# A change to a kernel

A Trainium2 kernel in Tile. Each change is traced through the code before it is run; then its result is given, and at the end why.

## The inputs

From the reference program:

~~~python
D_MODEL = 1024
BATCH = 1
SEQ = 256
DEPTH = 4
N_MIXERS = 3
N_RET_LAYERS = (DEPTH + 2) // 3
N_CONV_LAYERS = (DEPTH + 1) // 3
N_ATTN_LAYERS = DEPTH // 3
RET_QK_DIM = 256
RET_HEADS = D_MODEL // RET_QK_DIM
RET_V_DIM = 2 * RET_QK_DIM
RET_CHUNK = 128
RET_ROPE_BASE = 10000.0
RET_QK_WIDTH = RET_HEADS * RET_QK_DIM
RET_V_WIDTH = RET_HEADS * RET_V_DIM
RET_IN_WIDTH = 2 * RET_QK_WIDTH + 2 * RET_V_WIDTH
CONV_WIDTH = 31
CONV_PAD = (CONV_WIDTH - 1) // 2
ATTN_HEAD_DIM = 64
ATTN_HEADS = D_MODEL // ATTN_HEAD_DIM
DILATION_GROUPS = ((128, 1), (512, 4), (2048, 16))
N_ATTN_GROUPS = len(DILATION_GROUPS)
ATTN_IN_WIDTH = N_ATTN_GROUPS * 3 * ATTN_HEADS * ATTN_HEAD_DIM
ROPE_THETA = 500000.0
ROT_DIM = ATTN_HEAD_DIM // 4
FFN_HIDDEN = -(-8 * D_MODEL // (3 * 256)) * 256
RMS_EPS = 1e-6
LN_EPS = 1e-5
MASK_VALUE = -1e30
DEPTH_2 = 2
N_META = 16
EPS = 1e-6
A_HEADS = 4
A_WIDTH = D_MODEL
A_HEAD_DIM = A_WIDTH // A_HEADS
A_CHUNK = 64
B_WIDTH = D_MODEL
B_BLOCKS = 8
def setup_inputs(seed=0):
    out = dict(first_inputs(seed))
    for name, value in second_inputs(seed + 1).items():
        if name != "x":
            out[name + "_2"] = value
    return out
def setup_inputs(seed=0):
    import zlib
    import numpy as np
    out = dict(_drawn_inputs(seed))
    spreads = {}
    factors = {'mlstm_norm_2': 4.501,
     'lru_conv_b_2': 8.0,
     'lru_b_r_2': 200.0,
     'lru_b_i_2': 64.0,
     'c_lambda_2': 8.0,
     'c_subln_2': 20.739,
     'norm_mlp_2': 2.836,
     'lru_w_r_2': 3.277}
    for name, (base, spread) in spreads.items():
        noise = np.random.default_rng([zlib.crc32(name.encode()), seed]).standard_normal(out[name].shape)
        drawn = base * np.exp(spread * noise) if base else spread * noise
        out[name] = __import__('jax').numpy.asarray(drawn.astype(out[name].dtype))
    for name, factor in factors.items():
        out[name] = (out[name] * factor).astype(out[name].dtype)
    return out
~~~

## The kernel

This version passes the check below. Parts that the changes do not touch are left out, as marked.

~~~python
import math
from collections import deque
from contextlib import ExitStack, contextmanager
import numpy as np
import concourse.bacc as bacc
import concourse.bass as bass
import concourse.tile as tile
from concourse import mybir
from concourse.bass_utils import run_bass_kernel_spmd
F32 = mybir.dt.float32
F32R = mybir.dt.float32r
BF16 = mybir.dt.bfloat16
# ... lines 13 to 17 left out
S = 256
NM = 16
T2 = S + NM
FF = 2816
NU = FF // 128
EPS = 1e-6
# ... lines 24 to 45 left out
TOK1 = [(0, 128), (128, 128)]
TOK2 = [(0, 128), (128, 128), (256, 16)]
# ... lines 48 to 95 left out
class Times:
# ... lines 97 to 99 left out
    def span(ap):
        steps = [list(d) for d in ap.ap]
        o = ap.offset % steps[0][0] if steps[0][0] else ap.offset
        return o, o + sum((n - 1) * st for st, n in steps[1:] if st > 0) + 1
# ... lines 104 to 114 left out
class Engine:
# ... lines 116 to 120 left out
    def cost(self, name, out, ins, args):
# ... lines 122 to 127 left out
        if self.kind == "s":
# ... lines 129 to 131 left out
            if tab is not None and tab != self.table:
# ... lines 133 to 136 left out
    def __getattr__(self, name):
        f = getattr(self.engine, name)
        def call(*args, **kw):
# ... lines 140 to 144 left out
            ins = [x for x in ap if not any(x is o for o in outs)]
# ... lines 146 to 156 left out
class Kern:
    def __init__(self, nc, tc, ctx, ap, stop_after=None):
# ... lines 159 to 167 left out
        self.psp = P("ps", 1, space=PSUM)
# ... lines 169 to 184 left out
        self.feeder = None
# ... lines 186 to 194 left out
    def _advance(self, q):
        nc = self.nc
        while self.n_dma < self.nq // 2 and self.n_dma * 2 <= q + self.PD:
# ... lines 198 to 201 left out
        while self.n_split < self.nq and self.n_split <= q + self.PS:
# ... lines 203 to 209 left out
            if i % 2:
                self.raw.pop(i // 2)
            self.n_split += 1
    def blk(self, name, layer, r0, c0, n=1):
        q, pos = divmod(self.nblk, 8)
        assert pos + n <= 8
        if pos == 0:
            if self.nblk != self.hold:
                self._advance(q)
            self.q_hi.pop(q - 2, None)
            self.q_lo.pop(q - 2, None)
# ... lines 221 to 245 left out
    def w(self, *aps):
        return max([self.times.read(x.t if isinstance(x, Bank) else x) for x in aps]) + 0.05 - self.now
# ... lines 248 to 267 left out
    def bank(self):
        while not self.free:
# ... lines 270 to 275 left out
    def need(self, n, keep=None):
        while len(self.free) < n + (0 if self.idle else self.keep if keep is None else keep):
            yield 0.3
        yield max(self.bank_free.get(b, 0.0) for b in list(self.free)[:n]) - self.now
        while len(self.free) < n:
            yield 0.3
        return [self.bank() for _ in range(n)]
    def lock(self, name, most=1):
        while self.locks.get(name, 0) >= most:
# ... lines 285 to 288 left out
    def spawn(self, gen, after=0.0):
        item = [gen, self.now + after]
        self.bg.append(item)
        return item
# ... lines 293 to 308 left out
    def until(self, cond):
        n = 0
        while not cond():
# ... lines 312 to 320 left out
    def setup(self):
# ... lines 322 to 329 left out
        self.R = cp.tile([128, T2], F32, name="R")
# ... lines 331 to 383 left out
        self.ve.tensor_scalar(d, zc, 1.0, -2.0, ALU.mult, ALU.add)
        self.ve.reciprocal(d, d)
        self.ve.tensor_tensor(zc, zc, d, ALU.mult)
        p = self.log1p_series(zc, sh, "dl", 8)
        self.ve.tensor_tensor(ln, ln, p, ALU.subtract)
        self.ve.tensor_tensor(ln, ln, big, ALU.mult)
        self.lg = self.cp.tile(sh, F32, name="lg")
        self.ve.tensor_tensor(self.lg, p, ln, ALU.add)
    def decay_tables(self, j, dp):
        nc = self.nc
        for h in range(4):
            f = self.lg[:, 8 * j + h:8 * j + h + 1]
            b = self.lg[:, 8 * j + 4 + h:8 * j + 5 + h]
# ... lines 397 to 407 stand in the diff
                self.mm(ps[:n, tt:tt + 1], s[:, t0:t0 + n], self.onesD if w is None else w,
                        i == 0 and tt == 0, i == len(srcs) - 1)
    def rms_root(self, tiles, eps, ps):
        nc = self.nc
        nt = len(tiles)
        ms = self.small([128, 3], "ms")
        rs = self.small([128, 3], "rs")
        if nt == 3:
            self.gp.memset(ms[:, 2:3], 1.0)
            self.ve.tensor_scalar(ms[:, 0:2], ps[:, 0:2], eps, None, ALU.add)
            self.ve.tensor_scalar(ms[:NM, 2:3], ps[:NM, 2:3], eps, None, ALU.add)
        else:
            self.ve.tensor_scalar(ms[:, 0:2], ps[:, 0:2], eps, None, ALU.add)
        self.gp.tensor_tensor(rs[:, :nt], ms[:, :nt], self.half[:, :nt], ALU.pow)
        return ms, rs
    def bcast(self, rs, tiles, ps, o=0):
        for tt, (t0, n) in enumerate(tiles):
            self.mm(ps[:, o + t0:o + t0 + n], rs[:n, tt:tt + 1].to_broadcast([n, 128]), self.ident[:n, :n],
                    tt == 0, True)
    def prenorm_chunk(self, c, src, gain, T, perm):
        nc = self.nc
        view = (lambda a: a.rearrange("p (j i a) -> p j i a", j=4, i=4)) if perm else (lambda a: a)
        h, l = view(self.xh[:, c, :T]), view(self.xl[:, c, :T])
        g = self.vec(gain, c)
        self.ve.tensor_scalar(h, src, g, None, ALU.mult)
        if perm:
            for j in range(4):
                self.ve.scalar_tensor_tensor(out=l[:, j], in0=src[:, j], scalar=g, in1=h[:, j].bitcast(F32),
                                               op0=ALU.mult, op1=ALU.subtract)
        else:
            self.ve.scalar_tensor_tensor(out=l, in0=src, scalar=g, in1=h.bitcast(F32),
                                           op0=ALU.mult, op1=ALU.subtract)
        if c == 0:
            self.acc = self.bk.tile([128, T2], F32, name="acc", tag="acc")
            self.sc.activation(view(self.acc[:, :T]), src, AF.Square)
        else:
            sq = self.bk.tile([128, T2], F32, name="sq", tag="sq", bufs=2)
# ... lines 445 to 463 stand in the diff
    def xk(self, k, T):
        return self.xh[:, k, :T], self.xl[:, k, :T]
    def xtok(self, k, t0, n):
        return self.xh[:, k, t0:t0 + n], self.xl[:, k, t0:t0 + n]
    def view1(self, c, perm):
        v = self.X[:, c, NM:]
        return v.rearrange("p (a i j) -> p j i a", i=4, j=4) if perm else v
    def kouter(self, T, outs, key, afterk):
        for k in range(KD):
            self.feed(2)
            if k == 0:
                ws = []
                xh, xl = self.xk(0, T)
                for n, (b, o, first) in enumerate(outs):
                    w = self.blk(*key(0, n))
                    ws.append(w)
                    self.mm(b[:, o:o + T], w[0], xh, first, False)
                    self.mm(b[:, o:o + T], w[1], xh, False, False)
                for n, (b, o, first) in enumerate(outs):
                    self.mm(b[:, o:o + T], ws[n][0], xl, False, False)
            else:
                for n, (b, o, first) in enumerate(outs):
                    self.mmB(b[:, o:o + T], self.blk(*key(k, n)), self.xk(k, T), False, k == KD - 1)
    def splitp(self, src, T=T2):
        hh = self.hidp.tile([128, T], F32R, name="hh", tag="hh")
        hl = self.hidp.tile([128, T], F32R, name="hl", tag="hl")
        self.ve.tensor_copy(hh, src)
        self.ve.tensor_tensor(hl, src, hh.bitcast(F32), ALU.subtract)
        return hh, hl
# ... lines 493 to 515 left out
    def post_chunk(self, c):
# ... lines 517 to 525 left out
        if self.p_bias is None:
# ... lines 527 to 530 left out
        acc = self.p_acc
        if c0 == 0:
            self.p_acc = sq
        elif c0 == 2:
            self.gp.tensor_tensor(acc, acc, sq, ALU.add)
        elif c0 == 4:
            self.ve.tensor_tensor(acc, acc, sq, ALU.add)
            self.ve.tensor_tensor(acc[:, 0], acc[:, 0], acc[:, 1], ALU.add)
        elif c0 == 6:
            self.ve.tensor_tensor(acc[:, 0], acc[:, 0], sq[:, 0], ALU.add)
        else:
            self.p_srcs = [acc[:, 0], sq[:, 0]]
# ... lines 543 to 551 left out
    def post_copy(self, c0, n, m, on_vector):
        nc = self.nc
        for j in range(n):
            g = self.vec(self.p_gain, c0 + j)
            dst, src = self.mt[:, c0 + j], m[:, j]
            bias = None if self.p_bias is None else self.bg_out[:, c0 + j:c0 + j + 1]
            if j >= n - on_vector:
                if bias is None:
# ... lines 560 to 562 left out
            elif bias is None:
# ... lines 564 to 566 left out
    def boundary(self, perm, gain2, perm2=False, full=False):
        nc = self.nc
        T = T2 if full else S
        self.drain()
        ps = self.bank()
        self.rms_stat(self.p_srcs, TOK1, ps)
        self.warm(self.WARM[0])
        _, rs = self.rms_root(TOK1, EPS, ps)
        self.bcast(rs, TOK1, ps)
        self.warm(self.WARM[1])
        def scale(c):
            tmp = self.bk1.tile([128, S], F32, name="ptmp", tag="ptmp", bufs=3)
            self.ve.tensor_tensor(tmp, self.mt[:, c], ps[:, :S], ALU.mult)
# ... lines 580 to 582 left out
        def feed():
            scale(0)
            for c in range(KD):
# ... lines 586 to 588 left out
                self.prenorm_chunk(c, src, gain2, T, perm2)
                if c == 0:
                    scale(1)
                if c == KD - 1:
                    self.rel(ps)
                yield
        self.feeder = feed()
# ... lines 596 to 598 left out
    def feed(self, n=1):
        for _ in range(n):
            if self.feeder is not None and next(self.feeder, True):
                self.feeder = None
# ... lines 603 to 611 left out
        if i < 3:
            self.boundary(False, f"n{i + 1}0", perm2=(i + 1) % 3 == 2)
        else:
            self.boundary(False, "mix0", full=True)
    def retention(self, i, j):
        nc = self.nc
        st = {}
        rcs = self.const("rcs").rearrange("p (a t) -> p a t", a=2)
        self.Dm = self.w1.tile([128, 4, 2, S], F32, name="Dm")
        dp = self.wk.tile([128, 2, 2, S], F32, name="dp", tag="vg0")
        nc.sync.dma_start(out=dp, in_=self.ap["c_dp"].rearrange("p (a m t) -> p a m t", a=2, m=2))
        rt = self.w1.tile([128, 2, S], F32, name="rt", tag="rt")
        def w_qk(k, h, w, c):
# ... lines 625 to 631 stand in the diff
        for a in range(2):
            self.ve.tensor_tensor(rt[:, a], rcs[:, a], self.R[:, :S], ALU.mult)
        rs = self.rs
        def rope(h, w, b):
            p = b[:, :2 * S].rearrange("p (a t) -> p a t", a=2)
            t1 = self.w1.tile([128, 2, S], F32, name="t1", tag="t1")
            t2 = self.w1.tile([128, 2, S], F32, name="t2", tag="t2")
            for a, t in ((0, t1), (1, t2)):
                self.ve.tensor_tensor(t, p, rt[:, a:a + 1].to_broadcast([128, 2, S]), ALU.mult)
            self.rel(b)
            o = self.wk.tile([128, 2, S], F32, name="qk", tag=f"qk{w}")
            self.ve.tensor_tensor(o[:, 0], t1[:, 0], t2[:, 1], ALU.subtract)
            self.ve.tensor_tensor(o[:, 1], t1[:, 1], t2[:, 0], ALU.add)
            st[h, w] = o
# ... lines 646 to 652 left out
                rope(h, w, p)
        def project_vg(h):
            for w in range(2):
                o = self.wk.tile([128, 2, 512], F32, name="vg", tag=f"vg{w}")
                p = [self.bank() for _ in range(2)]
                for k in range(KD):
                    b = self.blk("ret_w_in", j, k * 128, 2048 + w * 2048 + h * 512, 4)
                    for tt, (t0, n) in enumerate(TOK1):
                        self.mmA(p[tt], b, self.xtok(k, t0, n), k == 0, k == KD - 1)
                for tt in range(2):
                    self.sc.activation(o[:, tt], p[tt].t, AF.Silu if w else AF.Copy, scale=rs[:, tt:tt + 1])
                    self.rel(p[tt])
                st[h, 2 + w] = o
# ... lines 666 to 703 stand in the diff
                tp, = yield from self.need(1)
                for c in range(2):
                    for nt in range(2):
                        self.tr(tp[:, c * S + nt * 128:c * S + nt * 128 + 128],
                                y[:, nt, (2 * half + c) * 128:(2 * half + c) * 128 + 128], self.ident)
# ... lines 709 to 731 stand in the diff
        for k in range(12):
            self.until(lambda: k in yk)
            for c in range(KD):
                self.out_mm(c, self.blk("ret_w_out", j, k * 128, c * 128), yk[k], k == 0, False)
            used[0] += 1
        self.until(lambda: 15 in yk)
        self.post_begin(f"n{i}1", 4)
        for c in range(KD):
            for k in range(12, 16):
                self.out_mm(c, self.blk("ret_w_out", j, k * 128, c * 128), yk[k], False, k == 15)
            self.post_chunk(c)
    def ffn(self, i):
        nc = self.nc
        hid = {}
        def evac(u, b):
            yield from self.wait_R()
            yield from self.lock("evac", 3)
            t = self.wk.tile([128, 2, S], F32, name="t1", tag="t1", bufs=3)
# ... lines 750 to 758 stand in the diff
            self.unlock("evac")
# ... lines 760 to 766 stand in the diff
            self.spawn(evac(u, B[u]))
        def unit(u):
            p = self.bank()
            for g in range(2):
                for k in range(KD):
                    self.mmB(p[:, g * S:(g + 1) * S], self.blk(*w_in(k, u, g)), self.xk(k, S), k == 0, k == KD - 1)
            self.spawn(evac(u, p))
        def out(u, c, last=False):
            self.out_mm(c, self.blk("ffn_w_out", i, u * 128, c * 128), hid[u], u == 0, last)
        nout = 0
        unit(4)
        self.out_alloc()
        for u in range(5, NU):
# ... lines 780 to 785 left out
        while nout < NU - 3:
# ... lines 787 to 797 left out
    def conv(self, i, j):
# ... lines 799 to 809 left out
        def evac(c, b):
# ... lines 811 to 814 left out
            self.ve.tensor_tensor(t, pv, self.R[:, None, :S].to_broadcast([128, 2, S]), ALU.mult)
            self.rel(b)
            sg = self.wk.tile([128, S], F32, name="sg", tag="sg")
            self.sc.activation(sg, t[:, 1], AF.Sigmoid, bias=self.vec("cb_in", 8 + c))
            yield 1.0
            self.ve.scalar_tensor_tensor(out=U[:, c, 15:15 + S], in0=t[:, 0], scalar=self.vec("cb_in", c), in1=sg,
# ... lines 821 to 825 left out
        def taps(c):
# ... lines 827 to 833 left out
            acc = self.wk.tile([128, S], F32, name="cacc", tag="cacc", bufs=3)
# ... lines 835 to 839 left out
            for n in range(max(len(pe), n_dv)):
                if 1 <= n < len(pe):
                    self.mm(b[:, :S], dg.pop(pe[n - 1]), U[:, c, pe[n - 1]:pe[n - 1] + S], n == 1, False)
# ... lines 843 to 852 left out
                if n < len(po):
                    k = po[n]
                    if n == 0:
                        self.sc.activation(acc, U[:, c, k:k + S], AF.Copy, scale=w(k))
                    else:
                        pr = self.wk.tile([128, S], F32, name="cpr", tag="cpr", bufs=3)
                        self.sc.activation(pr, U[:, c, k:k + S], AF.Copy, scale=w(k))
                        self.gp.tensor_tensor(acc, acc, pr, ALU.add)
                yield 0.45
            self.mm(b[:, :S], dg.pop(pe[-1]), U[:, c, pe[-1]:pe[-1] + S], False, True)
# ... lines 863 to 865 left out
            self.ve.tensor_tensor(cv[:, c], cv[:, c], acc, ALU.add)
            done.add(c)
        def stats():
            while not {0, 1} <= done:
                yield 0.5
            b, = yield from self.need(1)
            self.rms_stat([cv[:, 0], cv[:, 1]], TOK1, b, self.ones256)
# ... lines 873 to 875 left out
            self.bcast(mu, TOK1, b)
# ... lines 877 to 882 left out
            for c in range(KD):
                while c not in done:
# ... lines 885 to 897 left out
            self.rms_stat([a1, cv[:, KD - 1]], TOK1, b)
            yield 0.1
            self.rms_stat([a2, sq], TOK1, Shift(b, 2))
            m = self.small([128, 4], "lnm")
            self.ve.tensor_copy(m, b[:, :4])
            q = self.small([128, 2], "lnq")
            self.ve.tensor_tensor(q, m[:, 0:2], m[:, 0:2], ALU.mult)
            self.ve.scalar_tensor_tensor(out=q, in0=m[:, 2:4], scalar=LN_EPS, in1=q, op0=ALU.add, op1=ALU.subtract)
            rs = self.small([128, 2], "lnr")
            self.gp.tensor_tensor(rs, q, self.half[:, :2], ALU.pow)
            nm = self.small([128, 2], "lnn")
            self.ve.scalar_tensor_tensor(out=nm, in0=m[:, 0:2], scalar=-1.0, in1=rs, op0=ALU.mult, op1=ALU.mult)
            yield 1.2
            self.bcast(rs, TOK1, b)
            self.bcast(nm, TOK1, b, S)
            ln["b"] = b
# ... lines 914 to 920 stand in the diff
            self.spawn(evac(c, B[c]))
        self.spawn(stats())
        for c in range(4, KD):
            p = self.bank()
            for g in range(2):
                for k in range(KD):
                    self.mmB(p[:, g * S:(g + 1) * S], self.blk(*w_in(k, c, g)), self.xk(k, S), k == 0, k == KD - 1)
            self.spawn(evac(c, p))
        self.drain()
        b = ln["b"]
        yk = []
        self.out_alloc()
        self.post_begin(f"n{i}1", 3, "cb_out")
        def act(c):
# ... lines 935 to 937 left out
            s = self.wk.tile([128, S], F32, name="sg", tag="sg")
# ... lines 939 to 948 left out
        self.rel(b)
        for c in range(KD):
            for k in range(5, KD):
                self.out_mm(c, self.blk("conv_w_out", j, k * 128, c * 128), yk[k], False, k == KD - 1)
            self.post_chunk(c)
    def attention(self, i, j):
        nc = self.nc
        W = 1024
        def col(g, w, c):
            return g * 3 * W + w * W + c
        def vtile(b):
            return self.wk.tile([128, 2, 3, 512], F32, name="av", tag="av", bufs=2)
        acs = self.const("acs").rearrange("p (a t) -> p a t", a=2)
# ... lines 962 to 968 stand in the diff
                w = self.blk("attn_w_in", j, k * 128, col(g, 2, 0), 4)
                for tt, (t0, n) in enumerate(TOK1):
                    self.mmA(B[g, tt], w, self.xtok(k, t0, n), k == 0, k == KD - 1)
        self.until(lambda: self.Rok)
        rs = self.rs
        qt = self.w1.tile([128, 2, S], F32, name="qt", tag="rt")
        kt = acs
        for g in range(3):
            for tt in range(2):
                self.sc.activation(v[0][:, tt, g], B[g, tt].t, AF.Copy, scale=rs[:, tt:tt + 1])
                self.rel(B[g, tt])
        self.ve.tensor_tensor(kt, acs, self.R[:, None, :S].to_broadcast([128, 2, S]), ALU.mult)
        self.ve.tensor_scalar(qt, kt, -0.125, None, ALU.mult)
        st = {}
        def project_v(b):
            v[b] = vtile(b)
            for g in range(3):
                p = [self.bank() for _ in range(2)]
                for k in range(KD):
                    w = self.blk("attn_w_in", j, k * 128, col(g, 2, 512 * b), 4)
                    for tt, (t0, n) in enumerate(TOK1):
                        self.mmA(p[tt], w, self.xtok(k, t0, n), k == 0, k == KD - 1)
                for tt in range(2):
                    self.sc.activation(v[b][:, tt, g], p[tt].t, AF.Copy, scale=rs[:, tt:tt + 1])
                    self.rel(p[tt])
        def project_qk(c):
            for g in range(3):
# ... lines 996 to 1003 left out
                self.ve.stream_shuffle(sh.rearrange("p a t -> p (a t)"), p[:, :2 * S], SHUF)
                for w, tab in ((0, qt), (1, kt)):
                    self.ve.tensor_tensor(o[:, w], p[:, w * S:(w + 1) * S], tab[:, 0], ALU.mult)
                self.rel(p)
                for w, tab in ((0, qt), (1, kt)):
                    self.ve.tensor_tensor(sh[:, w], sh[:, w], tab[:, 1], ALU.mult)
                self.ve.tensor_tensor(o, o, sh, ALU.add)
                st[c, g] = o
        yk = {}
        def core(c):
            qk = [st.pop((c, g)) for g in range(3)]
            vb = v[c // 4]
            pts = {}
# ... lines 1017 to 1083 stand in the diff
        self.out_alloc()
        for k in range(KD - 2):
            self.until(lambda: k in yk)
            for c in range(KD):
                self.out_mm(c, self.blk("attn_w_out", j, k * 128, c * 128), yk[k], k == 0, False)
        self.post_begin(f"n{i}1", 2)
        for c in range(KD):
            for k in (KD - 2, KD - 1):
                self.until(lambda: k in yk)
                self.out_mm(c, self.blk("attn_w_out", j, k * 128, c * 128), yk[k], False, k == KD - 1)
            self.post_chunk(c)
    def res_add(self, c, p, gain=None):
        nc = self.nc
        self.ve.tensor_tensor(self.X[:, c], self.X[:, c], p[:, :T2], ALU.add)
        self.rel(p)
        if gain is not None:
            self.prenorm_chunk(c, self.X[:, c], gain, T2, False)
    def ab_setup(self):
        nc = self.nc
        lam = self.vec("lam", 0, 8)
        sp = self.softplus_tail(lam, [128, 8], "la")
# ... lines 1105 to 1107 left out
        self.ve.tensor_tensor(spl, sp, mx, ALU.add)
# ... lines 1109 to 1122 left out
        self.ve.tensor_tensor(self.nlam, dots[:, 1:2], dots[:, 0:1], ALU.subtract)
        self.ve.tensor_scalar(self.nlam, self.nlam, -LAMBDA_INIT, None, ALU.add)
        self.sub2 = self.cp.tile([128, 1], F32, name="sub2")
        self.ve.tensor_scalar(self.sub2, self.vec("subln", 0), 1.0 - LAMBDA_INIT, None, ALU.mult)
    def ab(self):
        nc = self.nc
        wr = self.w1.tile([128, 16, 128], F32, name="wr")
        nc.sync.dma_start(out=wr, in_=self.ap["lru_w"])
        tri = self.const("tri")
        st, yk, G = {}, {}, {}
        def col(w, h, c):
            return w * 1024 + h * 256 + c * 128
        def w_in(k, c0):
# ... lines 1136 to 1142 stand in the diff
            w, h, c = n
            t = self.wk.tile([128, T2], F32, name="pq", tag=f"p{w}{c}")
            self.sc.copy(t, p[:, :T2])
            self.rel(p)
            st[n] = t
        def project(n):
            p = self.bank()
            for k in range(KD):
                self.mmB(p[:, :T2], self.blk(*w_in(k, col(*n))), self.xk(k, T2), k == 0, k == KD - 1)
            keep(n, p)
        gs = self.w1.tile([128, T2], F32, name="gs")
        self.sc.copy(gs[:8], B["g"][:8, :T2])
        self.rel(B["g"])
# ... lines 1156 to 1159 left out
        def gate_chain():
            yield from self.wait_R()
            rs, ms = self.rs, self.ms
            self.ve.tensor_scalar(kr, rs, 1.0 / 16, None, ALU.mult)
            self.ve.tensor_scalar(hr, rs, 0.5, None, ALU.mult)
            ri = self.w1.tile([128, 3], F32, name="ri")
            self.ve.tensor_tensor(ri, ms, rs, ALU.mult)
            G.update(rs=rs)
            p, = yield from self.need(1)
            for tt, (t0, n) in enumerate(TOK2):
# ... lines 1170 to 1173 left out
            for tt, (t0, n) in enumerate(TOK2):
                self.ve.scalar_tensor_tensor(out=gf[:n, tt], in0=p[:n, 8 * tt:8 * tt + 8], scalar=rs[:n, tt:tt + 1],
# ... lines 1176 to 1179 left out
            sp = self.softplus_tail(f, [128, 3, 4], "gs")
            lf = self.w1.tile([128, 3, 4], F32, name="glf")
            self.ve.tensor_scalar(lf, f, 0.0, None, ALU.min)
            self.ve.tensor_tensor(lf, lf, sp, ALU.subtract)
            yield 4.5
            p, = yield from self.need(1)
            for tt, (t0, n) in enumerate(TOK2):
                for a in range(tt + 1):
                    na = TOK2[a][1]
# ... lines 1189 to 1193 left out
            for tt, (t0, n) in enumerate(TOK2):
# ... lines 1195 to 1200 left out
            for tt, (t0, n) in enumerate(TOK2):
# ... lines 1202 to 1210 left out
            for tt, (t0, n) in enumerate(TOK2):
# ... lines 1212 to 1215 left out
            for tt, (t0, n) in enumerate(TOK2):
# ... lines 1217 to 1225 left out
        def core(h):
            while "em" not in G or (3, h, 1) not in st:
                yield 0.5
            yield from self.lock("core")
            rs = G["rs"]
            q = [st.pop((0, h, c)) for c in range(2)]
            k = [st.pop((1, h, c)) for c in range(2)]
# ... lines 1233 to 1251 left out
            A = self.wk.tile([128, 432], F32, name="A", tag="pn", bufs=1)
# ... lines 1253 to 1258 left out
            sg = self.w1.tile([128, 3, 256], F32, name="osg", tag="osg")
            self.gp.memset(vt[:, :, 256:258], 1.0)
            for w, dst in ((2, vt), (3, sg)):
                src = [st.pop((w, h, c)) for c in range(2)]
                for tt, (t0, n) in enumerate(TOK2):
# ... lines 1264 to 1266 left out
                    self.sc.activation(dst[:n, tt, :256], p[:n, :256], AF.Copy if w == 2 else AF.Tanh,
                                         scale=(rs if w == 2 else hr)[:n, tt:tt + 1])
                    self.rel(p)
                    yield 0.2
            ss = self.small([128, 3], "mss")
            dn = self.small([128, 3], "mdn")
            self.gp.memset(ss, 1.0)
# ... lines 1274 to 1276 left out
            for tt, (t0, n) in enumerate(TOK2):
                num, = yield from self.need(1)
                for a in range(tt + 1):
                    na, o0 = TOK2[a][1], seg[a][4] + t0 - seg[a][2]
                    self.mm(num[:n, :258], A[:na, o0:o0 + n], vt[:na, a], a == 0, a == tt)
                yield 0.1
                self.ve.scalar_tensor_tensor(out=wv[:n, tt], in0=sg[:n, tt], scalar=1.0, in1=num[:n, :256],
# ... lines 1284 to 1286 left out
                self.sc.activation(sg[:n, tt], wv[:n, tt], AF.Square, accum_out=ss[:n, tt:tt + 1])
# ... lines 1288 to 1290 left out
            rr = self.small([128, 3], "rr3")
            self.ve.scalar_tensor_tensor(out=ss, in0=ss, scalar=1.0 / 256, in1=dn, op0=ALU.mult, op1=ALU.add)
            self.gp.tensor_tensor(rr, ss, self.half, ALU.pow)
            yield 1.2
            for tt, (t0, n) in enumerate(TOK2):
                self.ve.tensor_scalar(wv[:n, tt], wv[:n, tt], rr[:n, tt:tt + 1], None, ALU.mult)
            yield 0.6
            for c in range(2):
                tp, = yield from self.need(1)
                for tt, (t0, n) in enumerate(TOK2):
                    self.tr(tp[:, t0:t0 + n], wv[:n, tt, c * 128:c * 128 + 128], self.ident[:n, :n])
                hh = self.hidp.tile([128, T2], F32R, name="hh", tag="hh")
                hl = self.hidp.tile([128, T2], F32R, name="hl", tag="hl")
                mn = self.vec("mnorm", 2 * h + c)
                self.sc.activation(hh, tp[:, :T2], AF.Copy, scale=mn)
                yield 0.4
                self.ve.scalar_tensor_tensor(out=hl, in0=tp[:, :T2], scalar=mn, in1=hh.bitcast(F32),
                                               op0=ALU.mult, op1=ALU.subtract)
                self.rel(tp)
                yk[2 * h + c] = (hh, hl)
            self.unlock("core")
# ... lines 1312 to 1317 left out
        def rec(c, p):
# ... lines 1319 to 1321 left out
            self.ve.tensor_tensor(xb[:, 3:3 + T2], p[:, :T2], self.R, ALU.mult)
# ... lines 1323 to 1345 left out
        def gate(c, p):
            g = self.wk.tile([128, T2], F32, name="gx", tag="gx", bufs=LRU_B)
            self.ve.tensor_tensor(g, p[:, :T2], self.R, ALU.mult)
            self.rel(p)
            lru.setdefault(c, {}).update(g=g)
        def rec_fin(cs):
            while not all("xc" in lru.get(c, {}) and "g" in lru[c] for c in cs):
# ... lines 1353 to 1360 left out
            for c in cs:
                d = lru.pop(c)
# ... lines 1363 to 1372 left out
        self.spawn(gate_chain())
        self.until(lambda: self.Rok)
        def head(h):
# ... lines 1376 to 1378 left out
            self.spawn(core(h), 0.5)
        def recs(cs):
            for c in cs:
                self.spawn(rec(c, raw(0, c)))
                gate(c, raw(1024, c))
            self.spawn(rec_fin(cs))
# ... lines 1385 to 1395 left out
    def out2(self, name, order, ops, early, gain, layer=0):
# ... lines 1397 to 1400 left out
        acc = [self.bank() for c in range(na)]
        for k in order[:early]:
            self.until(lambda: k in ops)
            for c in range(na):
                self.mmB(acc[c][:, :T2], w(k, c), ops[k], k == first, False)
        for c in range(KD):
            p, ks = (acc[c], order[early:]) if c < na else (self.bank(), order)
            for k in ks:
                self.until(lambda: k in ops)
                self.mmB(p[:, :T2], w(k, c), ops[k], k == first, k == order[-1])
            self.res_add(c, p, gain)
    def mlp(self, l, gain):
        nc = self.nc
        hid = {}
        def evac(u, p):
            yield from self.wait_R()
            yield from self.lock("evac", 2)
            t = self.wk.tile([128, T2], F32, name="hf2", tag="xb")
# ... lines 1419 to 1426 stand in the diff
            return "mlp_w1_2", l, k * 128, u * 128
        def unit(u):
            p = self.bank()
            for k in range(KD):
# ... lines 1431 to 1437 stand in the diff
        for u in range(6, 18):
            unit(u)
        self.out2("mlp_w2_2", list(range(16)), hid, 0, None, l)
        for u in range(18, 32):
            unit(u)
        self.out2("mlp_w2_2", list(range(16, 32)), hid, 14, gain, l)
    def diff(self):
        nc = self.nc
        st, yk = {}, {}
        def w_in(k, n):
            return "c_w_in_2", 0, k * 128, n[0] * 1024 + n[1] * 128
        ccs = self.const("ccs").rearrange("p (a t) -> p a t", a=2)
# ... lines 1450 to 1456 stand in the diff
        qt = self.w1.tile([128, 2, T2], F32, name="cqt", tag="cqt")
        kt = self.w1.tile([128, 2, T2], F32, name="ckt", tag="ckt")
        self.ve.tensor_tensor(kt, ccs, self.R[:, None, :].to_broadcast([128, 2, T2]), ALU.mult)
        self.ve.tensor_scalar(qt, kt, -0.125, None, ALU.mult)
        idb = self.w1.tile([128, 128], BF16, name="idb")
        mkb = self.w1.tile([128, 128], BF16, name="mkb")
        self.ve.tensor_copy(idb, self.ident)
        self.ve.tensor_copy(mkb, cmask)
        def keep(n, p):
            w, h = n
            t = self.wk.tile([128, T2], F32, name="cq", tag=f"p{w}", bufs=3)
            if w == 2:
                self.sc.copy(t, p[:, :T2])
# ... lines 1470 to 1479 left out
            st[n] = t
# ... lines 1481 to 1486 left out
        def core(h):
            yield from self.lock("soft")
            q, k = st.pop((0, h)), st.pop((1, h))
            pd, E, rds = [], {}, {}
            for tts in ((0, 1), (2,)):
                sp = yield from self.need(2)
                at = {}
                for tt in tts:
                    t0, n = TOK2[tt]
                    nk, o = t0 + n, t0 if tt < 2 else 0
                    for a in range(2):
                        r = slice(64 * a, 64 * a + 64)
                        s = at[tt, a] = sp[a][:n, o:o + nk]
                        self.mm(s, q[r, t0:nk], k[r, :nk], True, False)
                    for a in range(2):
                        self.mm(sp[a][:n, o + t0:o + nk], idb[:n, :n], mkb[:n, :n], False, True)
                yield 0.2
                for tt in tts:
                    t0, n = TOK2[tt]
# ... lines 1506 to 1508 left out
                    for a in range(2):
                        self.ve.tensor_reduce(out=mn[:n, a:a + 1], in_=at[tt, a], op=ALU.min,
                                                axis=mybir.AxisListType.X)
                    for a in range(2):
                        s = self.wk.tile([128, T2], F32, name="cs", tag=f"cs{a}", bufs=3)
                        self.sc.activation(s[:n, :nk], at[tt, a], AF.Exp, scale=-1.0, bias=mn[:n, a:a + 1],
# ... lines 1515 to 1518 left out
                self.rel(*sp)
            yield 0.4
            for tt, (t0, n) in enumerate(TOK2):
# ... lines 1522 to 1533 left out
            while (2, h) not in st:
                yield 0.3
            v = st.pop((2, h))
            pv, = yield from self.need(1)
            for tt, (t0, n) in enumerate(TOK2):
                self.tr(pv[:n, tt * 128:tt * 128 + 128], v[:, t0:t0 + n], self.ident)
            vt = self.wk.tile([128, 3, 128], F32, name="cvt", tag="cvt")
            for tt, (t0, n) in enumerate(TOK2):
                self.sc.activation(vt[:n, tt], pv[:n, tt * 128:tt * 128 + 128], AF.Copy, scale=rs[:n, tt:tt + 1])
            self.rel(pv)
            yield 0.3
            pT = self.wk.tile([128, 432], F32, name="cpT", tag="as")
            tp, = yield from self.need(1)
            for a, (s0, na) in enumerate(TOK2):
                for tt in range(a, 3):
                    t0, n = TOK2[tt]
                    o0 = offs[a] + t0 - s0
                    self.tr(tp[:na, o0:o0 + n], pd[tt][:n, s0:s0 + na], self.ident[:n, :n])
            self.sc.copy(pT[:, :416], tp[:, :416])
            self.sc.copy(pT[:16, 416:], tp[:16, 416:432])
            self.rel(tp)
            yield 1.0
            ss = self.small([128, 3], "mss")
            self.gp.memset(ss, 1.0)
            op, = yield from self.need(1)
            for tt, (t0, n) in enumerate(TOK2):
                for a in range(tt + 1):
                    s0, na = TOK2[a]
                    o0 = offs[a] + t0 - s0
                    self.mm(op[:n, tt * 128:tt * 128 + 128], pT[:na, o0:o0 + n], vt[:na, a], a == 0, a == tt)
            for tt, (t0, n) in enumerate(TOK2):
                junk = self.w1.tile([128, 512], F32, name="junk", tag="junk")
                self.sc.activation(junk[:n, :128], op[:n, tt * 128:tt * 128 + 128], AF.Square,
                                     accum_out=ss[:n, tt:tt + 1])
            yield 0.8
            rr = self.small([128, 3], "rr3")
            self.ve.tensor_scalar(ss, ss, 1.0 / 128, EPS, ALU.mult, ALU.add)
            self.gp.tensor_tensor(rr, ss, self.half, ALU.pow)
            yield 1.2
            y = self.wk.tile([128, 3, 128], F32, name="cy", tag="cy")
            for tt, (t0, n) in enumerate(TOK2):
                self.sc.activation(y[:n, tt], op[:n, tt * 128:tt * 128 + 128], AF.Copy, scale=rr[:n, tt:tt + 1])
            self.rel(op)
            yield 0.8
            tp, = yield from self.need(1)
            for tt, (t0, n) in enumerate(TOK2):
                self.tr(tp[:, t0:t0 + n], y[:n, tt], self.ident[:n, :n])
            hh = self.hidp.tile([128, T2], F32R, name="hh", tag="hh")
            hl = self.hidp.tile([128, T2], F32R, name="hl", tag="hl")
            self.sc.activation(hh, tp[:, :T2], AF.Copy, scale=self.sub2)
            yield 0.4
            self.ve.scalar_tensor_tensor(out=hl, in0=tp[:, :T2], scalar=self.sub2, in1=hh.bitcast(F32),
                                           op0=ALU.mult, op1=ALU.subtract)
            self.rel(tp)
            yk[h] = (hh, hl)
# ... lines 1589 to 1591 left out
        self.spawn(core(0), 1.0)
        self.spawn(core(1), 4.0)
        for h in range(2, KD):
            for w in range(3):
                project((w, h))
                if w == 1:
                    self.until(lambda: h - 2 in yk)
                    self.spawn(core(h), 1.0)
        self.out2("c_w_out_2", list(range(8)), yk, 7, "mlp1")
    def final(self):
        nc = self.nc
        acc = self.bk.tile([128, T2], F32, name="acc", tag="acc")
        for c in range(KD):
            if c == 0:
                self.sc.activation(acc[:, :S], self.X[:, c, NM:], AF.Square)
            else:
                sq = self.bk.tile([128, T2], F32, name="sq", tag="sq", bufs=2)
                self.sc.activation(sq[:, :S], self.X[:, c, NM:], AF.Square)
                if c < KD - 1:
                    self.gp.tensor_tensor(acc[:, :S], acc[:, :S], sq[:, :S], ALU.add)
        ps = self.bank()
        self.rms_stat([acc[:, :S], sq[:, :S]], TOK1, ps)
        _, rs = self.rms_root(TOK1, EPS, ps)
        self.bcast(rs, TOK1, ps)
        for c in range(0, KD, 2):
            o = self.wk.tile([128, 2, S], F32, name="fo", tag="t1", bufs=4)
            for a in range(2):
                self.ve.scalar_tensor_tensor(out=o[:, a], in0=self.X[:, c + a, NM:], scalar=self.vec("fin", c + a),
                                               in1=ps[:, :S], op0=ALU.mult, op1=ALU.mult)
# ... lines 1621 to 1661 left out
def pack(inputs):
    f = {k: np.asarray(v) for k, v in inputs.items()}
    c = {}
    chunks = lambda a: np.ascontiguousarray(a.reshape(-1, 128).T)
    xT = lambda a: np.ascontiguousarray(a.T.reshape(KD, 128, -1).transpose(1, 0, 2))
# ... lines 1667 to 1714 left out
def kernel(**inputs):
# ... lines 1716 to 1723 left out
    return np.ascontiguousarray(out.transpose(1, 0, 2).reshape(D, S).T).reshape(1, S, D)
~~~

## The check

Each version is built for the chip and then run in the instruction-level simulator with its race detector on. The run must end, and the outputs must be finite and agree with the reference within bounds. A version can fail by a data race, a semaphore race, a deadlock, NaN or inf, wrong values, a read of memory that it has not written, or a refusal by the build. The simulator fills memory that was never written with NaN and refuses most reads of bytes that still belong to an earlier tile. Tile gives a tile its slot at its first write; tiles of one tag take their slots in the order in which the code first writes them, while other ready work may be reordered; a deadlock over slots is found when the kernel is built.

## Change 1, to the kernel above

~~~diff
--- before.py
+++ after.py
@@ -397,11 +397,13 @@
             e = self.wk.tile([128, 128], F32, name="de", tag="de")
             self.ve.tensor_scalar(e, dp[:, 0, 0, 0:128], f, None, ALU.mult)
             self.ve.scalar_tensor_tensor(out=e, in0=dp[:, 1, 0, 0:128], scalar=b, in1=e, op0=ALU.mult, op1=ALU.add)
+            yield self.w(e)
             self.sc.activation(self.Dm[:, h, 0, 128:], dp[:, 0, 0, 128:], AF.Exp, scale=f)
             self.sc.activation(self.Dm[:, h, 1, 0:128], dp[:, 1, 1, 0:128], AF.Exp, scale=b)
             self.sc.activation(self.Dm[:, h, 0, 0:128], e, AF.Exp)
             self.sc.activation(self.Dm[:, h, 1, 128:], e, AF.Exp)
-            yield 1.0
+            self.tabs = h
+            yield self.w(self.Dm[:, h])
     def rms_stat(self, srcs, tiles, ps, w=None):
         for i, s in enumerate(srcs):
             for tt, (t0, n) in enumerate(tiles):
@@ -445,19 +447,24 @@
             self.sc.activation(view(sq[:, :T]), src, AF.Square)
             self.gp.tensor_tensor(self.acc[:, :T], self.acc[:, :T], sq[:, :T], ALU.add)
     def prenorm_finish(self, T, tiles):
+        while self.feeder is not None:
+            yield 0.3
+        yield self.w(self.acc[:, :T])
         ps, = yield from self.need(1, 0)
         self.rms_stat([self.acc[:, :T]], tiles, ps)
+        yield self.w(ps)
         ms, rs = self.rms_root(tiles, EPS, ps)
-        yield 2.6
+        yield self.w(rs)
         self.bcast(rs, tiles, ps)
+        yield self.w(ps)
         self.sc.copy(self.R[:, :T], ps[:, :T])
         self.rel(ps)
         self.ms, self.rs = ms, rs
-        yield 0.3
+        yield self.w(self.R[:, :T])
         self.Rok = True
-    def start_norm(self, T, tiles, after):
+    def start_norm(self, T, tiles):
         self.Rok = False
-        self.spawn(self.prenorm_finish(T, tiles), after)
+        self.spawn(self.prenorm_finish(T, tiles))
     def wait_R(self):
         while not self.Rok:
             yield 0.2
@@ -625,7 +632,7 @@
             return "ret_w_in", j, k * 128, w * 1024 + h * 256 + c * 128
         hw = [(h, w) for h in range(2) for w in range(2)]
         B = {n: self.bank() for n in hw}
-        self.start_norm(S, TOK1, 16.0)
+        self.start_norm(S, TOK1)
         self.kouter(S, [(B[n], c * S, c == 0) for n in hw for c in range(2)],
                     lambda k, m: w_qk(k, *hw[m // 2], m % 2), None)
         self.until(lambda: self.Rok)
@@ -666,38 +673,45 @@
         yk, used = {}, [0]
         def core(h):
             yield from self.lock("core")
+            while (h, 1) not in st:
+                yield 0.3
             q, k = st[h, 0], st[h, 1]
+            yield self.w(q, k)
             sp, = yield from self.need(1)
             for mt in range(2):
                 for c in range(2):
                     self.mm(sp[:, mt * S:(mt + 1) * S], k[:, c, mt * 128:(mt + 1) * 128], q[:, c], c == 0, c == 1)
             at = self.wk.tile([128, 2, S], F32, name="at", tag="at", bufs=1)
-            yield 0.2
+            while self.tabs < h:
+                yield 0.3
+            yield self.w(sp, self.Dm[:, h])
             self.ve.scalar_tensor_tensor(out=at, in0=sp[:, :2 * S].rearrange("p (a t) -> p a t", a=2),
-                                           scalar=1.0 / 16, in1=self.Dm[:, h], op0=ALU.mult, op1=ALU.mult)
+                                         scalar=1.0 / 16, in1=self.Dm[:, h], op0=ALU.mult, op1=ALU.mult)
             self.rel(sp)
-            yield 2.0
             while (h, 3) not in st:
-                yield 0.5
+                yield 0.3
             v, g = st[h, 2], st[h, 3]
             ss = self.small([128, 2], "ss")
             rr = self.small([128, 2], "rr")
             y = self.wk.tile([128, 2, 512], F32, name="y", tag="y", bufs=1)
+            yield self.w(at, v)
             op = yield from self.need(2)
             for nt in range(2):
                 o = op[nt]
                 for mt in range(2):
                     self.mm(o, at[:, mt, nt * 128:(nt + 1) * 128], v[:, mt], mt == 0, mt == 1)
+                yield self.w(o)
                 self.sc.activation(y[:, nt], o.t, AF.Square, accum_out=ss[:, nt:nt + 1])
-                yield 0.3
+            yield self.w(ss)
             self.ve.tensor_scalar(ss, ss, 1.0 / 512, EPS, ALU.mult, ALU.add)
             self.gp.tensor_tensor(rr, ss, self.half[:, :2], ALU.pow)
-            yield 1.2
+            yield self.w(rr, g)
             for nt in range(2):
                 self.ve.scalar_tensor_tensor(out=y[:, nt], in0=op[nt].t, scalar=rr[:, nt:nt + 1], in1=g[:, nt],
-                                               op0=ALU.mult, op1=ALU.mult)
+                                             op0=ALU.mult, op1=ALU.mult)
                 self.rel(op[nt])
-            yield 2.0
+                yield 0.3
+            yield self.w(y)
             for half in range(2):
                 while 4 * h + 2 * half + 2 > 12 + used[0]:
                     yield 0.3
@@ -709,23 +723,26 @@
                 for c in range(2):
                     hh = self.hidp.tile([128, S], F32R, name="hh", tag="hh")
                     hl = self.hidp.tile([128, S], F32R, name="hl", tag="hl")
+                    yield self.w(tp)
                     self.sc.copy(hh, tp[:, c * S:(c + 1) * S])
+                    yield self.w(hh)
                     self.ve.tensor_tensor(hl, tp[:, c * S:(c + 1) * S], hh.bitcast(F32), ALU.subtract)
                     yk[4 * h + 2 * half + c] = (hh, hl)
                 self.rel(tp)
-                yield 0.3
+                yield 0.1
             self.unlock("core")
         rope(0, 0, B[0, 0])
         rope(0, 1, B[0, 1])
+        self.tabs = -1
         tables = self.spawn(self.decay_tables(j, dp))
-        self.spawn(core(0), 6.0)
+        self.spawn(core(0))
         rope(1, 0, B[1, 0])
         rope(1, 1, B[1, 1])
         project_vg(0)
         for h in range(1, 4):
             if h >= 2:
                 project_qk(h)
-            self.spawn(core(h), 3.5)
+            self.spawn(core(h))
             self.until(lambda: tables not in self.bg)
             project_vg(h)
         self.out_alloc()
@@ -750,9 +767,10 @@
             pv = b[:, :2 * S].rearrange("p (a t) -> p a t", a=2)
             self.ve.tensor_tensor(t, pv, self.R[:, None, :S].to_broadcast([128, 2, S]), ALU.mult)
             self.rel(b)
+            yield self.w(t)
             sg = self.wk.tile([128, S], F32, name="sg", tag="sg", bufs=3)
             self.sc.activation(sg, t[:, 0], AF.Silu)
-            yield 1.0
+            yield self.w(sg)
             h = self.wk.tile([128, S], F32, name="hf", tag="hf", bufs=3)
             self.ve.tensor_tensor(h, sg, t[:, 1], ALU.mult)
             hid[u] = self.splitp(h, S)
@@ -760,7 +778,7 @@
         def w_in(k, u, g):
             return "ffn_w_in", i, k * 128, g * FF + u * 128
         B = [self.bank() for _ in range(4)]
-        self.start_norm(S, TOK1, 15.5)
+        self.start_norm(S, TOK1)
         self.kouter(S, [(B[u], g * S, g == 0) for u in range(4) for g in range(2)],
                     lambda k, m: w_in(k, m // 2, m % 2), None)
         for u in range(4):
@@ -914,7 +932,7 @@
         self.ones256 = self.cp.tile([128, 1], F32, name="ones256")
         self.ve.memset(self.ones256, 1.0 / 256)
         B = [self.bank() for _ in range(4)]
-        self.start_norm(S, TOK1, 15.5)
+        self.start_norm(S, TOK1)
         self.kouter(S, [(B[c], g * S, g == 0) for c in range(4) for g in range(2)],
                     lambda k, m: w_in(k, m // 2, m % 2), None)
         for c in range(4):
@@ -962,7 +980,7 @@
         amask = self.const("amask").rearrange("p (a k) -> p a k", a=2)
         v = {0: vtile(0)}
         B = {(g, tt): self.bank() for g in range(3) for tt in range(2)}
-        self.start_norm(S, TOK1, 20.0)
+        self.start_norm(S, TOK1)
         for k in range(KD):
             self.feed(2)
             for g in range(3):
@@ -1017,67 +1035,67 @@
             def scores(hh):
                 r = slice(64 * hh, 64 * hh + 64)
                 ss = []
+                yield self.w(*qk)
                 for q in range(2):
                     sp, = yield from self.need(1)
                     qs = slice(128 * q, 128 * q + 128)
                     self.mm(sp[:, 0:S], qk[0][r, 0, qs], qk[0][r, 1, :], True, True)
                     for g in (1, 2):
                         self.mm(sp[:, 128 + 128 * g:256 + 128 * g], qk[g][r, 0, qs], qk[g][r, 1, qs], True, True)
-                    yield 0.1
+                    yield self.w(sp)
                     s = self.wk.tile([128, 512], F32, name="as", tag="as")
                     mn = self.small([128, 1], "mn")
                     self.ve.tensor_tensor_reduce(out=s, in0=sp.t, in1=amask[:, q], scale=1.0, scalar=3e38,
                                                    op0=ALU.add, op1=ALU.min, accum_out=mn)
                     self.rel(sp)
                     den = self.small([128, 1], "den")
+                    yield self.w(s)
                     self.sc.activation(s, s, AF.Exp, scale=-1.0, bias=mn, accum_out=den)
                     ss.append((s, den))
-                    yield 0.4
-                yield 0.8
                 for q, (s, den) in enumerate(ss):
+                    yield self.w(s)
                     rd = self.small([128, 1], "rd")
                     self.ve.reciprocal(rd, den)
                     pn = self.wk.tile([128, 512], F32, name="pn", tag="pn", bufs=2)
                     self.ve.tensor_scalar(pn, s, rd, None, ALU.mult)
                     pts[hh, q] = pn
-                    yield 0.4
             def values(hh, op):
                 r = slice(64 * hh, 64 * hh + 64)
                 vc = (c % 4) * 128 + 64 * hh
                 pT = []
                 for q in range(2):
+                    pn = pts.pop((hh, q))
+                    yield self.w(pn)
                     tp, = yield from self.need(1)
-                    pn = pts.pop((hh, q))
                     for b in range(4):
                         self.tr(tp[:, b * 128:b * 128 + 128], pn[:, b * 128:b * 128 + 128], self.ident)
+                    yield self.w(tp)
                     pt = self.wk.tile([128, 4, 128], F32, name="pt", tag="pt")
                     self.sc.copy(pt, tp[:].rearrange("p (b t) -> p b t", b=4))
                     self.rel(tp)
                     pT.append(pt)
-                    yield 0.3
-                yield 0.6
                 for q in range(2):
+                    yield self.w(pT[q])
                     for b, (tt, g) in enumerate(((0, 0), (1, 0), (q, 1), (q, 2))):
                         self.mm(op[r, 128 * q:128 * q + 128], vb[:, tt, g, vc:vc + 64], pT[q][:, b], b == 0, b == 3)
-                    yield 0.1
             yield from self.lock("core")
             yield from scores(0)
-            yield 2.0
             op, = yield from self.need(1)
             yield from values(0, op)
             yield from scores(1)
-            yield 2.0
             yield from values(1, op)
+            yield self.w(op)
             hh_ = self.hidp.tile([128, S], F32R, name="hh", tag="hh")
             hl_ = self.hidp.tile([128, S], F32R, name="hl", tag="hl")
             self.sc.copy(hh_, op[:, :S])
+            yield self.w(hh_)
             self.ve.tensor_tensor(hl_, op[:, :S], hh_.bitcast(F32), ALU.subtract)
             self.rel(op)
             yk[c] = (hh_, hl_)
             self.unlock("core")
         for c in range(KD):
             project_qk(c)
-            self.spawn(core(c), 3.0)
+            self.spawn(core(c))
             if c == 2:
                 project_v(1)
             self.until(lambda: c - 1 < 0 or c - 1 in yk)
@@ -1136,7 +1154,7 @@
             return "ab_w_in_2", 0, k * 128, c0
         names = ["g", (0, 0, 0), (0, 0, 1), (1, 0, 0), (1, 0, 1), (2, 0, 0)]
         B = {n: self.bank() for n in names}
-        self.start_norm(T2, TOK2, 10.0)
+        self.start_norm(T2, TOK2)
         self.kouter(T2, [(B[n], 0, True) for n in names],
                     lambda k, m: ("gates", 0, k * 128, 0) if m == 0 else w_in(k, col(*names[m])), None)
         def keep(n, p):
@@ -1419,8 +1437,9 @@
             self.ve.scalar_tensor_tensor(out=t, in0=p[:, :T2], scalar=0.0, in1=self.R, op0=ALU.max, op1=ALU.mult)
             self.rel(p)
             s = self.wk.tile([128, T2], F32, name="hs2", tag="xc")
+            yield self.w(t)
             self.sc.activation(s, t, AF.Square)
-            yield 0.8
+            yield self.w(s)
             hid[u] = self.splitp(s)
             self.unlock("evac")
         def w1(k, u):
@@ -1431,7 +1450,7 @@
                 self.mmB(p[:, :T2], self.blk(*w1(k, u)), self.xk(k, T2), k == 0, k == KD - 1)
             self.spawn(evac(u, p))
         B = [self.bank() for _ in range(6)]
-        self.start_norm(T2, TOK2, 10.0)
+        self.start_norm(T2, TOK2)
         self.kouter(T2, [(B[u], 0, True) for u in range(6)], w1, None)
         for u in range(6):
             self.spawn(evac(u, B[u]))
@@ -1450,7 +1469,7 @@
         cmask = self.const("cmask")
         names = [(w, h) for h in range(2) for w in range(3)]
         B = {n: self.bank() for n in names}
-        self.start_norm(T2, TOK2, 10.0)
+        self.start_norm(T2, TOK2)
         self.kouter(T2, [(B[n], 0, True) for n in names], lambda k, m: w_in(k, names[m]), None)
         self.until(lambda: self.Rok)
         rs = self.rs
~~~

### Trace

1. Hunks in order.
 - `decay_tables`: a wait after `e` (tag "de"), a new counter `self.tabs = h`, a wait on `Dm[:, h]` for `yield 1.0`.
 - `prenorm_finish`/`start_norm`: the `after` argument goes; a loop on `self.feeder`; waits on `acc`, `ps`, `rs`, `R`. One bank.
 - `retention`: `start_norm` call; `core` waits for `st[h, 1]`, `tabs`, and operands; tags "at", "y", "hh", "hl", small "ss", "rr", banks `sp`, `op`, `tp`; spawn delays dropped.
 - `ffn`: waits around "sg" and "hf"; `start_norm` call.
 - `conv`, `attention`, `ab`, `mlp`, `diff`: `start_norm` calls. `attention.scores/values` and `core`: operand waits; `pts.pop` moves above `need`. `mlp.evac`: waits around tag "xc".

2. Nature of the new yields. `w` returns `max([self.times.read(...)]) + 0.05 - self.now`, a float for the emitter's own clock; it issues no instruction and no semaphore. The generators decide only the order in which Python writes instructions. `need` already yields `max(self.bank_free...) - self.now`, a difference of the same kind that can be negative, so a negative value is already accepted. Tile still generates every dependency between engines. What can break is the order of writes in code, slot demand, or an emitter loop that never ends.

3. Arguments of `w`. Banks: `ps`, `sp`, `o`, `tp`, `op` come from `need`, which returns `self.bank()` objects, and `w` turns those into `x.t`. Others are whole tiles (`e`, `rs`, `y`, `pn`, `q`, `k`) or slices (`self.Dm[:, h]`, `self.acc[:, :T]`). The body of `Times.read` is left out. Whole tiles are also passed as operands to the engine wrappers, and `x.t` is used as an operand in the same way. Nothing printed shows a refused form. Every argument is written in code before its wait: `sp` by `mm`, `rr` by `gp.tensor_tensor`, `ss` by the two accumulating Squares, `pT[q]` by `sc.copy`.

4. `prenorm_finish` and the feeder. Can the loop `while self.feeder is not None` hang? `boundary` sets `self.feeder = feed()`, whose loop over 8 chunks has one yield each; the ninth `next` returns True and clears it. `kouter` calls `self.feed(2)` for each k: k=0 gives two steps, k=4 brings the total to ten, so it is cleared at k=4 at the latest. `attention` has its own loop with `self.feed(2)`. The main thread reaches `until(lambda: self.Rok)` only after kouter. `mlp` and `diff` follow `out2`, where `res_add` calls `prenorm_chunk` directly, so the feeder is already None there. Closed.

5. Does `acc` hold the right tile? `self.acc` is replaced in `prenorm_chunk` at c==0. The generator reads `self.acc` only after the feeder is None, that is after the last `gp.tensor_tensor(self.acc...)` is written in code. Without a feeder, all eight chunks were emitted before `start_norm`. The old delay only guessed this; the new loop states it. `Rok = False` is set before the spawn, so no reader takes the old `R`. The final write to `R` precedes `Rok = True`.

6. Bank for the statistics. `need(1, 0)` now runs sooner in most layers. Attention, ab, mlp and diff hold 6 of 8 banks during their first k loop; in attention boundary's `ps` is a seventh and is released at c==KD-1 inside the feeder, before the loop lets the generator on. Two banks are then available. The matmuls of `rms_stat` lie between accumulating matmuls of other banks. The first-matmul flag clears bits only over its own bank and quadrants, per the Trainium skill's PSUM page, so the open groups keep theirs.

7. `decay_tables` and `core` in retention, h=0. `self.tabs = -1` is set before `spawn(tables)` and `spawn(core(0))`. `core(0)` finds `st[0, 1]`, since `rope(0, 1, ...)` ran, takes one bank, writes the scores, then loops `while self.tabs < 0`. The tables generator needs no bank and no lock, so it runs on; after four Exp writes of head 0 `tabs` becomes 0. Only then is `self.Dm[:, h]` read. No read of an unwritten `Dm` is emitted. The second retention layer resets `tabs` before its spawn. For h=3, `tabs` is 3 once `until(lambda: tables not in self.bg)` passes.

8. Lock "core" across heads. `core(0)` holds it and waits for `st[0, 3]`, which the main thread makes in `project_vg(0)` through `self.bank()`; at that point `sp` has been released, so the core holds no bank. `core(1)` waits at the lock, then for `st[1, 3]`, made by `project_vg(1)`. Could a later core take the lock first and starve the hidp limit? With h=3, `4*3+2+2 = 16 > 12 + used` needs used ≥ 4, which chunks 0 to 3 of head 0 give on their own. No cycle even then.

9. Slots of "vg0" and "qk". dp takes a "vg0" slot; it is read by the tables, and `project_vg(1)` follows the `until` on tables. The pool's count is left out. `project_vg(2)` may reuse head 0's v. Per w there are 8 blocks with 2 token tiles of wide matmuls, so `project_vg(1)` is long against the rest of `core(0)`, whose reads of v come after `st[0, 3]`. The matmuls on q and k of head 0 now come earlier than with `spawn(core(0), 6.0)`. The case is not made tighter there; for later heads the fixed sums are replaced by real readiness, a small uncertainty in an emission order not visible.

10. Tags "at", "y" with bufs=1. Both are allocated under the core lock, and slots go at first write. All reads of one head's `y` by `tr` precede `unlock`, so the next head's first write is later in code. "hh" and "hl": `hh` is written, then a yield, then `hl`. Could another generator take an "hl" in between and cross the tags? In retention and attention only the locked core uses hidp, after `boundary`'s drain. No crossing.

11. ffn and mlp evac. `lock("evac", 3)` with "t1", "sg" and "hf" all at bufs=3: at any emitted write at most two other evacs have unfinished accesses. "sg" is created and written at once; `h` likewise. In mlp the limit is 2, and `s` is made before `yield self.w(t)` but written after it; the slot is given at the write, so nothing is reserved early. `hid` production is bounded by the units emitted. Units 0 to 17 come before `out2` on 0..15, whose operands stay live until c=7, so 18 live pairs were already demanded by the passing order. Closed.

12. Attention. `pts.pop((hh, q))` now precedes `need`; `scores(hh)` has filled both keys before `values`, and "pn" bufs=2 matches the two live. `s` is written by the vector reduce, waited on, then Exp rewrites it; `mn` and `den` are written before each use. `op` is held while `tp` is needed, as one bank at a time under the lock; the main thread waits at `c - 1 in yk` through `until`, holding no projection bank since `self.rel(p)` was called. `self.w(op)` after both `values` precedes a copy that Tile orders anyway.

13. Operands. No instruction is added or changed in shape, engine or dtype; the realigned lines are the same calls. SBUF totals do not move.

14. Weighing. The riskiest new access is the read of `Dm[:, h]` from a core spawned with no delay; `while self.tabs < h` closes it, with `self.tabs = h` placed after the four Exp writes. Next is `self.acc` without the 10 to 20 delay, closed by the feeder loop. What remains is a slot deadlock from a changed emission order, or an unseen limit in `until` or `Times.read`; neither follows from a printed line. The forecast is a pass.

Verdict before the run: it passes the check (chance of passing: 85 in 100).

### Result

The version passed the check.

## Why change 1 passed

A near version read memory that it had not written, or went out of bounds:

~~~text
RuntimeError: Attempt to read data for sbuf tensor Dm_273 (id: 60) accessed memory that's uninitialized
~~~

From that version to this one:

~~~diff
--- before.py
+++ after.py
@@ -403,4 +403,5 @@
             self.sc.activation(self.Dm[:, h, 0, 0:128], e, AF.Exp)
             self.sc.activation(self.Dm[:, h, 1, 128:], e, AF.Exp)
+            self.tabs = h
             yield self.w(self.Dm[:, h])
     def rms_stat(self, srcs, tiles, ps, w=None):
@@ -682,5 +683,7 @@
                     self.mm(sp[:, mt * S:(mt + 1) * S], k[:, c, mt * 128:(mt + 1) * 128], q[:, c], c == 0, c == 1)
             at = self.wk.tile([128, 2, S], F32, name="at", tag="at", bufs=1)
-            yield self.w(sp)
+            while self.tabs < h:
+                yield 0.3
+            yield self.w(sp, self.Dm[:, h])
             self.ve.scalar_tensor_tensor(out=at, in0=sp[:, :2 * S].rearrange("p (a t) -> p a t", a=2),
                                          scalar=1.0 / 16, in1=self.Dm[:, h], op0=ALU.mult, op1=ALU.mult)
@@ -731,4 +734,5 @@
         rope(0, 0, B[0, 0])
         rope(0, 1, B[0, 1])
+        self.tabs = -1
         tables = self.spawn(self.decay_tables(j, dp))
         self.spawn(core(0))
~~~

The change drops the fixed delays, among them the 6.0 on `self.spawn(core(0))`, so a retention `core(h)` can reach its `scalar_tensor_tensor` with `in1=self.Dm[:, h]` before `decay_tables` has written that head in code. Tile derives dependencies from the order in which the code writes instructions. A read emitted ahead of its producer therefore gets no edge to it and finds unwritten bytes.

The near version shows this. It has only `yield self.w(sp)` before that read, and it stops with "Attempt to read data for sbuf tensor Dm_273 ... accessed memory that's uninitialized". The message names the tensor, not the head; head 0 is likely.

In the passing version `while self.tabs < h` holds the core. `self.tabs = h` stands after the four Exp activations that fill both halves of `Dm[:, h, 0]` and `Dm[:, h, 1]`, and `self.tabs = -1` is set before either generator is spawned. `w` alone could not do it: it gives a time for the emitter and waits for no write to be emitted. The rule on unwritten memory is the check's own; the emission-order rule follows from how the code is traced.

Another removed guess, the delay in `start_norm`, is replaced by `while self.feeder is not None`, which puts the statistics after the last write to `self.acc`.

On a chip. No chip run of this version is shown, and a pass in the simulator leaves that open.

The trace in hindsight. The forecast was right. Step 7 decided it: it runs `tabs` from -1 to 0 and places the read of `Dm[:, h]` after the four Exp writes. The near version's message confirms that this read fails without the counter.

Step 3 is right that every argument is written in code before its wait, but it does not give the reason for some of them: `self.w(self.acc[:, :T])` and `self.w(sp, self.Dm[:, h])`, for instance, have that property only through the loops of steps 5 and 7, and it is those loops, not the wait, that give the order.

Step 8 goes too far in "No cycle even then". That holds only if head 0 has already been through the lock: a `core(3)` that held the lock ahead of `core(0)` would wait for `used[0]` to reach 4, which needs the chunks of head 0. The code spawns `core(0)` long before `core(3)`, and the run passed.

Steps 3, 9 and 14 rest partly on left-out lines (`Times.read`, the pool's count, `until`). The pass settles the doubts about the form of the arguments and about a slot deadlock for this build.

To carry over. When fixed delays between emitting generators are replaced by waits on operand times, check for each operand made by another generator that a flag or loop keeps the reader back until the writes have been emitted; a time estimate does not.
